# A change to a kernel

A Trainium2 kernel in Tile for eight cores. Each change is traced through the code before it is run; then its result is given, and at the end why.

## The inputs

From the reference program:

~~~python
D_MODEL = 1024
BATCH = 1
SEQ = 2048
DEPTH = 1
HEAD_DIM = 64
D_MIX = D_MODEL
D_RWKV = D_MIX // 2
D_FOX = D_MIX - D_RWKV
H_RWKV = D_RWKV // HEAD_DIM
H_FOX = D_FOX // HEAD_DIM
DECAY_LORA = 64
AAA_LORA = 64
Q_BLOCK = 128
NORM_EPS = 1e-6
GN_EPS = 64e-5
RW_COLS = 3 * D_RWKV + DECAY_LORA + AAA_LORA
FOX_COLS = 3 * D_FOX + H_FOX
GATE_COLS = D_MIX
D_IN_PROJ = RW_COLS + FOX_COLS + GATE_COLS
kernel_name = "hymba_rwkv7_fox_hybrid"
_first_inputs = setup_float32
_narrow_inputs = setup_float32
~~~

The reference program's inputs, by name, type and shape, before any split over the cores:

~~~text
x: bfloat16 [1, 2048, 1024]
norm_g: bfloat16 [1, 1024]
w_in: bfloat16 [1, 1024, 4232]
rw_mu: bfloat16 [1, 1664]
rw_w_up: bfloat16 [1, 64, 512]
rw_w0: bfloat16 [1, 512]
rw_a_up: bfloat16 [1, 64, 512]
rw_a0: bfloat16 [1, 512]
rw_k_k: bfloat16 [1, 512]
rw_k_a: bfloat16 [1, 512]
rw_r_k: bfloat16 [1, 8, 64]
rw_gn_g: bfloat16 [1, 512]
rw_gn_b: bfloat16 [1, 512]
fox_q_g: bfloat16 [1, 64]
fox_k_g: bfloat16 [1, 64]
fox_b_f: bfloat16 [1, 8]
w_out: bfloat16 [1, 1024, 1024]
final_g: bfloat16 [1024]
~~~

## The kernel

This version passes the check below.

~~~python
import math
from itertools import zip_longest
import numpy as np
import ml_dtypes
import concourse.bass as bass
import concourse.tile as tile
from concourse import mybir
F32 = mybir.dt.float32
BF = mybir.dt.bfloat16
ACT = mybir.ActivationFunctionType
ALU = mybir.AluOpType
AX = mybir.AxisListType
GROUPS = [list(range(8))]
NEG = -1.0e30
def input_shard_spec():
    every = ("core_a", "core_b", "hbm")
    spec = {nm: (None, every) for nm in ("rw_w0", "rw_a0", "rw_k_k", "rw_k_a", "rw_gn_g", "rw_gn_b")}
    spec["rw_r_k"] = (None, every, None)
    spec["rw_w_up"] = (None, None, every)
    spec["rw_a_up"] = (None, None, every)
    return spec
def _constants():
    i = np.arange(128)
    eye = np.eye(128)
    same = (i[:, None] // 64) == (i[None, :] // 64)
    s = (i % 64)[:, None]
    t = np.arange(64)[None, :]
    cols = {}
    cols["ident"] = eye
    cols["ones"] = same * 1.0
    cols["mq"] = np.where(i[None, :] > i[:, None], NEG, 0.0)
    cols["mk"] = np.where(i[None, :] < i[:, None], NEG, 0.0)
    cols["swap"] = np.roll(eye, 64, axis=1)
    cols["center"] = eye - same / 64.0
    strict = (s < t) * 1.0
    incl = (s <= t) * 1.0
    cols["m4"] = np.concatenate([strict, incl, strict, incl], 1)
    cols["eye2"] = (t == s) * 1.0
    def level(row, col, l):
        return ((row >> (l + 1)) == (col >> (l + 1))) & (((row >> l) & 1) == 1) & (((col >> l) & 1) == 0)
    cols["l0"] = level(s, t, 0) * 1.0
    for l in range(6):
        cols["lt%d" % l] = level(t, s, l) * 1.0
    where, at, parts = {}, 0, []
    for k, v in cols.items():
        where[k] = (at, v.shape[1])
        at += v.shape[1]
        parts.append(v)
    return np.concatenate(parts, 1).astype(np.float32), where
def kernel(tc, ins, outs):
    nc = tc.nc
    out = outs[0]
    x = ins["x"]
    w_in = ins["w_in"]
    const_np, where = _constants()
    ncol = const_np.shape[1]
    ctab = nc.inline_tensor(const_np.astype(ml_dtypes.bfloat16), name="ctab")
    ftab_np = np.zeros((128, 144), np.float32)
    ftab_np[0:8, 0:8] = np.triu(np.ones((8, 8)), 1)
    ftab_np[0:8, 8:16] = 1.0
    i128 = np.arange(128)
    ftab_np[:, 16:144] = (i128[:, None] % 64) == (i128[None, :] % 64)
    ftab = nc.inline_tensor(ftab_np, name="ftab")
    WARM = 12
    mtab_np = np.ones((8, 4), np.float32)
    mtab_np[0, 0] = 0.0
    mtab = nc.inline_tensor(mtab_np, name="mtab")
    from contextlib import ExitStack
    with ExitStack() as es:
        cp = es.enter_context(tc.sbuf_pool(name="cp", bufs=1))
        wk = es.enter_context(tc.sbuf_pool(name="wk", bufs=2))
        pa = es.enter_context(tc.psum_pool(name="pa", bufs=4))
        psc = es.enter_context(tc.psum_pool(name="psc", bufs=3))
        po = es.enter_context(tc.psum_pool(name="po", bufs=1))
        hpb = es.enter_context(tc.sbuf_pool(name="hpb", bufs=1))
        mid = tc.sbuf_pool(name="mid", bufs=1)
        mp_ = mid.__enter__()
        def T2(name):
            return mp_.tile([128, 1024], BF, name=name)
        early = tc.sbuf_pool(name="early", bufs=1)
        ep_ = early.__enter__()
        def PA(shape=(128, 512), dt=F32):
            return pa.tile(list(shape), dt, name="pa_t", tag="pa")
        def SC(shape=(128, 512), dt=F32):
            return psc.tile(list(shape), dt, name="ps_t", tag="ps")
        pid = nc.partition_id()
        E_ = mybir.EngineType
        man0 = tc.manual_schedule(engines={E_.PE, E_.Activation, E_.DVE, E_.Pool, E_.SP})
        man0.__enter__()
        hp = [hpb.tile([128, 8, 8, 128], BF, name="hp%d" % b, tag="hp%d" % b) for b in range(2)]
        hl = hpb.tile([128, 8, 2, 2, 64], BF, name="hl", tag="hl")
        f_all = cp.tile([8, 256], F32, name="f_all")
        cm0 = tc.collective(replica_groups=GROUPS, shared_outs=[h[:] for h in hp] + [hl[:], f_all[:]], sems=4)
        cc = cm0.__enter__()
        idn = cp.tile([128, 256], BF, name="idn")
        consts = cp.tile([128, ncol - 256], BF, name="consts")
        def C(k):
            a, n = where[k]
            return idn[:, a:a + n] if a < 256 else consts[:, a - 256:a - 256 + n]
        xa = ep_.tile([128, 2, 1024], BF, name="xa")
        xe = ep_.tile([4, 1024], BF, name="xe")
        def load_x(eng, j, q):
            eng.dma_start(out=xa[q * 64:q * 64 + 64, j, :], in_=x[0, bass.ds(pid * 64 + (j * 2 + q) * 512, 64), :])
        def load_xe(eng, b):
            eng.dma_start(out=xe[b:b + 1, :], in_=x[0, bass.ds(pid * 64 + (b * 512 - 1) if b else (pid * 64 + 511) & 511, 1), :])
        ngr = cp.tile([8, 128], BF, name="ngr")
        rows = cp.tile([12, 64], BF, name="rows")
        wl = ep_.tile([128, 8, 136], BF, name="wl")
        wv = w_in[0].rearrange("(k p) c -> p k c", p=128)
        wt = cp.tile([128, 8, 512], BF, name="wt")
        xm = cp.tile([4, 1], F32, name="xm")
        bfv = cp.tile([8, 1], BF, name="bfv")
        nc.scalar.preload_act_table_set("exp_and_others")
        nc.scalar.dma_start(out=idn[:], in_=ctab[:, 0:256])
        nc.sync.dma_start(out=ngr[:], in_=ins["norm_g"][0, :].rearrange("(k p) -> k p", p=128))
        load_x(nc.sync, 0, 0)
        load_x(nc.scalar, 0, 1)
        nc.sync.dma_start(out=wl[:, :, 0:128], in_=wv[:, :, 1536:1664])
        load_x(nc.scalar, 1, 0)
        load_x(nc.sync, 1, 1)
        nc.scalar.dma_start(out=wl[:, :, 128:136], in_=wv[:, :, 3200:3208])
        load_xe(nc.gpsimd, 0)
        load_xe(nc.gpsimd, 1)
        load_xe(nc.gpsimd, 2)
        load_xe(nc.gpsimd, 3)
        nc.sync.dma_start(out=rows[3:5, :], in_=ins["rw_mu"][0, 1536:1664].rearrange("(i c) -> i c", i=2))
        nc.sync.dma_start(out=rows[0:3, :], in_=ins["rw_mu"][0, 0:1536].rearrange("(i c) -> i c", i=3)[:, bass.ds(pid * 64, 64)])
        nc.sync.dma_start(out=xm[:], in_=mtab[bass.ds(pid, 1), :].rearrange("o (p c) -> (o p) c", c=1))
        for n, nm in enumerate(("rw_k_k", "rw_k_a", "rw_r_k", "rw_w0", "rw_a0", "fox_q_g", "fox_k_g")):
            src = ins[nm][0, :, :] if nm == "rw_r_k" else ins[nm][0:1, :]
            (nc.sync if n % 2 else nc.gpsimd).dma_start(out=rows[5 + n:6 + n, :], in_=src)
        offs = [0, 512, 1024, 2688, 3208, 3720, 1664, 2176]
        def load_w(eng, s):
            eng.dma_start(out=wt[:, :, s * 64:s * 64 + 64], in_=wv[:, :, bass.ds(pid * 64 + offs[s], 64)])
        wup = cp.tile([128, 64], BF, name="wup")
        load_w(nc.sync, 1)
        load_w(nc.sync, 0)
        load_w(nc.sync, 2)
        nc.sync.dma_start(out=wup[0:64, :], in_=ins["rw_w_up"][0])
        nc.sync.dma_start(out=wup[64:128, :], in_=ins["rw_a_up"][0])
        nc.sync.dma_start(out=bfv[:], in_=ins["fox_b_f"][0, :].rearrange("(p o) -> p o", o=1))
        ft = cp.tile([128, 144], F32, name="ft")
        gnr = cp.tile([128, 2, 64], BF, name="gnr")
        eps6 = cp.tile([128, 5], F32, name="eps6")
        for i, v in enumerate((1e-6, 64e-5, -0.5, 10.0 * math.log(2.0), 1e-30)):
            nc.vector.memset(eps6[:, i:i + 1], v)
        qa = cp.tile([128, 2048], BF, name="qa")
        ka = cp.tile([128, 2048], BF, name="ka")
        nc.vector.memset(qa[64:128, :], 0.0)
        nc.vector.memset(ka[64:128, :], 0.0)
        nc.vector.memset(qa[64:67, :], 1.0)
        raw, mix = {}, {}
        for nm in ("r", "k", "v"):
            raw[nm] = mp_.tile([128, 2, 514], BF, name="raw_" + nm)
            nc.vector.memset(raw[nm][0:64, 0, 1:2], 0.0)
            mix[nm] = cp.tile([128, 1024], BF, name="mix_" + nm)
        vfs = cp.tile([128, 1024], BF, name="vfs")
        thw = mp_.tile([128, 16, 66], F32, name="thw")
        nc.vector.memset(thw[:, :, 0:2], 0.0)
        rst = mp_.tile([128, 8, 66], BF, name="rst")
        nc.vector.memset(rst[:], 1.0)
        nc.vector.memset(rst[:, :, 0:2], 0.0)
        tha = T2("tha")
        cs = mp_.tile([128, 16, 66], F32, name="cs")
        ep = mp_.tile([128, 16, 66], BF, name="ep")
        em = mp_.tile([128, 16, 64], BF, name="em")
        ar = cp.tile([128, 2, 16, 64], BF, name="ar")
        nb = cp.tile([128, 16, 64], BF, name="nb")
        kt = cp.tile([128, 16, 64], BF, name="kt")
        rp = cp.tile([128, 16, 64], BF, name="rp")
        ect = cp.tile([128, 16], F32, name="ect")
        kp = cp.tile([128, 1024], BF, name="kp")
        rh = cp.tile([128, 16, 2, 64], BF, name="rh")
        nbt = cp.tile([128, 16, 64], BF, name="nbt")
        ktt = cp.tile([128, 16, 64], BF, name="ktt")
        vt = cp.tile([128, 16, 64], BF, name="vt")
        va = cp.tile([128, 16, 65], BF, name="va")
        nc.vector.memset(va[:, :, 64:65], 2.0)
        am = cp.tile([128, 16, 4, 64], BF, name="am")
        wu = cp.tile([128, 16, 2, 64], BF, name="wu")
        rpr = cp.tile([128, 16, 64], BF, name="rpr")
        qq = cp.tile([128, 16, 64], BF, name="qq")
        one8 = mp_.tile([8, 4, 64], F32, name="one8")
        nc.vector.memset(one8[:], 1.0)
        nc.vector.memset(one8[:, :, 0:1], 0.0)
        cex = cp.tile([8, 8], F32, name="cex")
        nc.vector.memset(cex[:], 0.0)
        zt = cp.tile([128, 128], BF, name="zt")
        nc.vector.memset(zt[:], 0.0)
        pv = PA((128, 8), BF)
        nc.tensor.transpose(pv[:], ngr[:], C("ident")[0:8, 0:8])
        ng = cp.tile([128, 8], F32, name="ng")
        nc.vector.tensor_copy(ng[:], pv[:])
        ss = cp.tile([128, 3], F32, name="ss")
        rs = cp.tile([128, 3], F32, name="rs")
        rt = cp.tile([128, 3], F32, name="rt")
        own = [ep_.tile([128, 8, 128], BF, name="own%d" % b) for b in range(2)]
        own_l = ep_.tile([128, 2, 2, 64], BF, name="own_l")
        f_own = ep_.tile([8, 2, 2, 64], F32, name="f_own")
        bf32 = cp.tile([8, 1], F32, name="bf32")
        vec = cp.tile([128, 9], F32, name="vec")
        omu = cp.tile([128, 4], F32, name="omu")
        V = lambda i: vec[:, i:i + 1]
        he = ep_.tile([128, 8, 4], BF, name="he")
        pes = ep_.tile([128, 4], F32, name="pes")
        def norm_sq(n, src, i):
            sq = wk.tile([128, 1024], BF, name="sq", tag="sq", bufs=1)
            nc.scalar.activation(sq[0:n], src, ACT.Square, accum_out=ss[0:n, i:i + 1])
        def norm_rs(n, i):
            nc.vector.tensor_scalar(rt[0:n, i:i + 1], ss[0:n, i:i + 1], 1.0 / 1024, 1e-6, ALU.mult, ALU.add)
            nc.gpsimd.tensor_tensor(rs[0:n, i:i + 1], rt[0:n, i:i + 1], eps6[0:n, 2:3], ALU.pow)
        def own_scale(j):
            nc.vector.tensor_scalar_mul(xa[:, j, :], xa[:, j, :], rs[:, j:j + 1])
        def own_tr(j, k0):
            pt = PA((128, 4, 128), BF)
            for k in range(4):
                nc.tensor.transpose(pt[:, k, :], xa[:, j, (k0 + k) * 128:(k0 + k + 1) * 128], C("ident"))
            nc.vector.tensor_tensor(own[j][:, k0:k0 + 4, :], pt[:], ng[:, k0:k0 + 4].unsqueeze(2).to_broadcast([128, 4, 128]), ALU.mult)
        low_done = []
        def own_low(j):
            pl = PA((128, 2, 64))
            for k in range(8):
                nc.tensor.matmul(pl[:], wl[:, k, 0:128], own[j][:, k, :], start=(k == 0), stop=(k == 7))
            lm = wk.tile([128, 2, 64], F32, name="lm", tag="lm")
            nc.scalar.activation(lm[:], pl[:], ACT.Copy, scale=omu[:, 3:4])
            nc.vector.scalar_tensor_tensor(lm[:, :, 1:64], pl[:, :, 0:63], V(3), lm[:, :, 1:64], ALU.mult, ALU.add)
            nc.vector.scalar_tensor_tensor(lm[:, :, 0], pes[:, 2 * j:2 * j + 2], V(3), lm[:, :, 0], ALU.mult, ALU.add)
            nc.scalar.activation(own_l[0:64, j], lm[0:64], ACT.Tanh)
            low_done.append(nc.vector.tensor_copy(own_l[64:128, j], lm[64:128]))
        def own_f(j):
            pf = PA((8, 128))
            for k in range(8):
                nc.tensor.matmul(pf[:], wl[:, k, 128:136], own[j][:, k, :], start=(k == 0), stop=(k == 7))
            nc.vector.tensor_scalar_add(f_own[:, j], pf[:].rearrange("p (q t) -> p q t", q=2), bf32[:])
        norm_sq(128, xa[:, 0, :], 0)
        norm_sq(128, xa[:, 1, :], 1)
        norm_sq(4, xe[:], 2)
        norm_rs(128, 0)
        own_scale(0)
        own_tr(0, 0)
        norm_rs(128, 1)
        own_tr(0, 4)
        own_scale(1)
        norm_rs(4, 2)
        nc.vector.tensor_mul(rs[0:4, 2:3], rs[0:4, 2:3], xm[:])
        nc.vector.tensor_scalar_mul(xe[:], xe[:], rs[0:4, 2:3])
        pv = PA((128, 12))
        for h in range(2):
            nc.tensor.matmul(pv[h * 64:h * 64 + 64, :], rows[0:12, :], C("ident")[0:12, 0:12], start=True, stop=True)
        nc.vector.tensor_copy(vec[0:64, 3:4], pv[0:64, 3:4])
        nc.vector.tensor_copy(vec[64:128, 3:4], pv[64:128, 4:5])
        nc.vector.tensor_copy(vec[:, 0:3], pv[:, 0:3])
        nc.vector.tensor_copy(vec[:, 4:9], pv[:, 5:10])
        nc.vector.tensor_scalar(omu[:], vec[:, 0:4], -1.0, 1.0, ALU.mult, ALU.add)
        own_tr(1, 0)
        own_tr(1, 4)
        pt = PA((128, 8, 4), BF)
        for k in range(8):
            nc.tensor.transpose(pt[:, k, :], xe[:, k * 128:(k + 1) * 128], C("ident")[0:4, 0:4])
        nc.vector.tensor_tensor(he[:], pt[:], ng[:].unsqueeze(2).to_broadcast([128, 8, 4]), ALU.mult)
        ple = PA((128, 4))
        for k in range(8):
            nc.tensor.matmul(ple[:], wl[:, k, 0:128], he[:, k, :], start=(k == 0), stop=(k == 7))
        nc.vector.tensor_copy(pes[:], ple[:])
        own_low(0)
        own_low(1)
        gate_t = cp.tile([1, 64], BF, name="gate_t")
        nc.sync.dma_start(out=gate_t[:], in_=own_l[0:1, 1, 1, :])
        nc.sync.dma_start(out=consts[:], in_=ctab[:, 256:])
        nc.vector.tensor_copy(bf32[:], bfv[:])
        own_f(0)
        own_f(1)
        load_w(nc.sync, 6)
        load_w(nc.sync, 7)
        load_w(nc.sync, 3)
        load_w(nc.sync, 4)
        load_w(nc.sync, 5)
        nc.sync.dma_start(out=ft[:], in_=ftab[:])
        nc.sync.dma_start(out=gnr[:, 0, :], in_=ins["rw_gn_g"][0, :].partition_broadcast(128))
        nc.sync.dma_start(out=gnr[:, 1, :], in_=ins["rw_gn_b"][0, :].partition_broadcast(128))
        pt_ = cp.tile([128, 16, 2, 64], BF, name="pt_")
        H = cp.tile([128, 32, 64], BF, name="H")
        def send(b):
            return cc.remote_dma_broadcast_einops(
                hp[b][:].rearrange("p r k t -> p r (k t)"), own[b][:].rearrange("p k t -> p (k t)"),
                remote_sem=cc.sems[b], repeat="R p c -> S p R c")
        send(0)
        nc.gpsimd.memset(pt_[:], 0.0)
        nc.gpsimd.memset(H[:], 0.0)
        nc.gpsimd.memset(ka[64:70, :], 1.0)
        cc.remote_dma_broadcast_einops(
            hl[:].rearrange("p r j q t -> p r (j q t)"), own_l[:].rearrange("p j q t -> p (j q t)"),
            remote_sem=cc.sems[2], repeat="R p c -> S p R c")
        send(1)
        inc = cc.remote_dma_broadcast_einops(f_all[:], f_own[:].rearrange("p j q t -> p (j q t)"), remote_sem=cc.sems[3], rearrange="R S c -> S R c")
        cc.wait_inc(cc.sems[0], 16, acquire=[hp[0][:]])
        cc.wait_inc(cc.sems[2], 16, acquire=[hl[:]])
        cc.wait_inc(cc.sems[3], inc, acquire=[f_all[:]])
        cc.wait_inc(cc.sems[1], 16, acquire=[hp[1][:]])
        cm0.__exit__(None, None, None)
        hv = cp.tile([128, 9], F32, name="hv")
        nc.vector.tensor_scalar_mul(hv[:], vec[:], 0.5)
        oka = cp.tile([128, 1], F32, name="oka")
        nc.vector.tensor_scalar(oka[:], V(5), -0.5, 1.0, ALU.mult, ALU.add)
        gq = cp.tile([128, 1], F32, name="gq")
        nc.vector.tensor_copy(gq[64:128], pv[64:128, 11:12])
        nc.vector.tensor_scalar_mul(gq[0:64], pv[0:64, 10:11], 0.125)
        lam = 0.5 * math.exp(-0.5)
        def proj2(s, j):
            p = PA()
            for k in range(8):
                for h in range(2):
                    nc.tensor.matmul(p[h * 64:h * 64 + 64, :], wt[:, k, s * 64:s * 64 + 64], hp[j][:, :, k, h * 64:h * 64 + 64], start=(k == 0), stop=(k == 7))
            return p
        qk = {}
        def projqk(b):
            p = SC()
            q = b % 2
            for k in range(8):
                nc.tensor.matmul(p[:], wt[:, k, 384:512], hp[b // 2][:, :, k, q * 64:q * 64 + 64], start=(k == 0), stop=(k == 7))
            s2 = wk.tile([128, 512], BF, name="s2", tag="b2")
            nc.scalar.activation(s2[:], p[:], ACT.Square)
            qk[b] = p, s2
        def qknorm(b):
            p, s2 = qk[b]
            pn = PA()
            nc.tensor.matmul(pn[:], C("ones"), s2[:], start=True, stop=True)
            ms = wk.tile([128, 512], F32, name="ms", tag="f4", bufs=4)
            nc.scalar.activation(ms[:], pn[:], ACT.Ln, scale=1.0 / 64, bias=eps6[:, 0:1])
            rn = wk.tile([128, 512], F32, name="rn", tag="f4", bufs=4)
            nc.scalar.activation(rn[:], ms[:], ACT.Exp, scale=-0.5)
            bs = slice(b * 512, (b + 1) * 512)
            nc.vector.scalar_tensor_tensor(qa[0:64, bs], p[0:64, :], gq[0:64], rn[0:64, :], ALU.mult, ALU.mult)
            nc.vector.scalar_tensor_tensor(ka[0:64, bs], p[64:128, :], gq[64:128], rn[64:128, :], ALU.mult, ALU.mult)
        def projraw(nm, s, j):
            p = proj2(s, j)
            rw_ = raw[nm]
            nc.scalar.copy(rw_[:, j, 2:514], p[:])
        def mixd(nm, s, j):
            rw_ = raw[nm]
            ms_ = mix[nm][:, j * 512:(j + 1) * 512]
            nc.vector.tensor_scalar_mul(ms_, rw_[:, j, 2:514], omu[:, s:s + 1])
            nc.vector.tensor_copy(rw_[64:128, j, 1:2], rw_[0:64, j, 513:514])
            if j:
                nc.vector.tensor_copy(rw_[0:64, 1, 1:2], rw_[64:128, 0, 513:514])
            nc.vector.scalar_tensor_tensor(ms_, rw_[:, j, 1:513], V(s), ms_, ALU.mult, ALU.add)
        def projv(j):
            p = proj2(3, j)
            nc.scalar.copy(vfs[:, j * 512:(j + 1) * 512], p[:])
        thbs = {}
        def wa(b):
            pw = PA()
            for h in range(2):
                nc.tensor.matmul(pw[h * 64:h * 64 + 64, :], wup[0:64, :], hl[0:64, :, b, h, :], start=True, stop=True)
            thb = wk.tile([128, 512], F32, name="thb", tag="f4", bufs=4)
            nc.scalar.activation(thb[:], pw[:], ACT.Tanh, scale=0.5, bias=hv[:, 7:8])
            thbs[b] = thb
            pw2 = PA()
            for h in range(2):
                nc.tensor.matmul(pw2[h * 64:h * 64 + 64, :], wup[64:128, :], hl[64:128, :, b, h, :], start=True, stop=True)
            nc.scalar.activation(tha[:, b * 512:(b + 1) * 512], pw2[:], ACT.Tanh, scale=0.5, bias=hv[:, 8:9])
        def wa_d(b):
            js = slice(b * 8, b * 8 + 8)
            nc.vector.tensor_scalar_add(thw[:, js, 2:66], thbs[b][:].rearrange("p (c t) -> p c t", t=64), 1.0)
            nc.vector.tensor_tensor_scan(
                cs[:, js].rearrange("p c t -> p (c t)"), rst[:].rearrange("p c t -> p (c t)"), thw[:, js].rearrange("p c t -> p (c t)"), 0.0, ALU.mult, ALU.add)
        def decays(j):
            js = slice(j * 8, j * 8 + 8)
            nc.scalar.activation(ep[:, js], cs[:, js], ACT.Exp, scale=-lam)
            nc.scalar.activation(em[:, js], cs[:, js, 2:66], ACT.Exp, scale=lam)
        HT = lambda name: wk.tile([128, 512], BF, name=name, tag=name, bufs=1)
        half_ = {}
        c3 = lambda a: a.rearrange("p (c t) -> p c t", t=64)
        def kkprep(j):
            kkr = HT("kkr")
            k2 = HT("k2")
            nc.vector.tensor_scalar_mul(kkr[:], mix["k"][:, j * 512:(j + 1) * 512], V(4))
            nc.vector.tensor_mul(k2[:], kkr[:], kkr[:])
            half_[j] = kkr, k2
        def kkprep2(j):
            kf = HT("kf")
            nc.vector.tensor_scalar(kf[:], tha[:, j * 512:(j + 1) * 512], hv[:, 5:6], oka[:], ALU.mult, ALU.add)
            nc.vector.tensor_mul(kp[:, j * 512:(j + 1) * 512], mix["k"][:, j * 512:(j + 1) * 512], kf[:])
        kkn = {}
        def kknorm(j):
            kkr, k2 = half_[j]
            pn = PA()
            nc.tensor.matmul(pn[:], C("ones"), k2[:], start=True, stop=True)
            km = wk.tile([128, 512], F32, name="km", tag="f4", bufs=4)
            nc.scalar.activation(km[:], pn[:], ACT.Ln, scale=float(2 ** 20), bias=eps6[:, 4:5])
            kn = wk.tile([128, 512], F32, name="kn", tag="f4", bufs=4)
            nc.scalar.activation(kn[:], km[:], ACT.Exp, scale=-0.5, bias=eps6[:, 3:4])
            kkn[j] = kn
        def kknorm_b(j):
            kkr, k2 = half_[j]
            kn = kkn[j]
            na = HT("na")
            nc.vector.tensor_scalar(na[:], tha[:, j * 512:(j + 1) * 512], -0.5, -0.5, ALU.mult, ALU.add)
            kk = HT("kk")
            nc.vector.scalar_tensor_tensor(kk[:], kn[:], 1e12, kkr[:], ALU.min, ALU.mult)
            js = slice(j * 8, j * 8 + 8)
            bs = slice(j * 512, (j + 1) * 512)
            nc.vector.tensor_mul(ar[:, 0, js], c3(kk[:]), ep[:, js, 1:65])
            nb0 = HT("nb0")
            nc.vector.tensor_mul(nb0[:], kk[:], na[:])
            nc.vector.tensor_mul(nb[:, js], c3(nb0[:]), em[:, js])
            nc.vector.tensor_mul(ar[:, 1, js], c3(mix["r"][:, bs]), ep[:, js, 2:66])
            nc.vector.tensor_mul(kt[:, js], c3(kp[:, bs]), em[:, js])
            for h in range(2):
                T0 = j * 8 + h * 4
                for par in range(2):
                    nc.gpsimd.tensor_copy(rp[par * 64:par * 64 + 64, T0:T0 + 4, :], ar[h * 64:h * 64 + 64, 1, j * 8 + par:j * 8 + 8:2, :])
                    q = 1 - par
                    nc.gpsimd.tensor_copy(ect[q * 64:q * 64 + 64, T0:T0 + 4], ep[h * 64:h * 64 + 64, j * 8 + par:j * 8 + 8:2, 65])
        half = lambda d: d.rearrange("p (h m) c -> p m h c", h=2)
        def tok(j, src, dst, eng):
            p = PA((128, 4, 128), BF)
            for m in range(4):
                nc.tensor.transpose(p[:, m, :], src(j * 4 + m), C("ident"))
            eng(half(dst[:, j * 8:j * 8 + 8]), p[:].rearrange("p m (h c) -> p m h c", h=2))
        flat = lambda a: (lambda m: a[:, 2 * m:2 * m + 2, :].rearrange("p c t -> p (c t)"))
        plain = lambda a: (lambda m: a[:, m * 128:(m + 1) * 128])
        def tok_vt(j):
            p = PA((128, 4, 128))
            for m in range(4):
                nc.tensor.matmul(p[:, m, :], plain(mix["v"])(j * 4 + m), C("center"), start=True, stop=True)
            nc.scalar.copy(half(vt[:, j * 8:j * 8 + 8]), p[:].rearrange("p m (h c) -> p m h c", h=2))
        def tok_va(j):
            tok(j, plain(vfs), va[:, :, 0:64], nc.scalar.copy)
        def tok_rh(j):
            tok(j, flat(ar[:, 0]), rh[:, :, 0, :], nc.scalar.copy)
        def tok_nb(j):
            tok(j, flat(nb), nbt[:], nc.scalar.copy)
        def tok_kt(j):
            tok(j, flat(kt), ktt[:], nc.scalar.copy)
        fa = mp_.tile([8, 256], F32, name="fa")
        dd = fa[:].rearrange("p (b t) -> p b t", b=4)
        fb = mp_.tile([8, 256], F32, name="fb")
        fc = mp_.tile([8, 4, 64], F32, name="fc")
        dp = mp_.tile([8, 3, 256], BF, name="dp")
        off = cp.tile([8, 4], F32, name="off")
        lastdma = []
        def fgate_a():
            nc.scalar.activation(fa[:], f_all[:], ACT.Abs)
            nc.scalar.activation(fa[:], fa[:], ACT.Exp, scale=-1.0)
            nc.scalar.activation(fa[:], fa[:], ACT.Ln, bias=1.0)
            nc.gpsimd.tensor_scalar_min(fb[:], f_all[:], 0.0)
            nc.gpsimd.tensor_sub(fb[:], fa[:], fb[:])
            nc.vector.tensor_tensor_scan(fc[:].rearrange("p b t -> p (b t)"), one8[:].rearrange("p b t -> p (b t)"), fb[:], 0.0, ALU.mult, ALU.add)
            nc.vector.tensor_copy(cex[:, 4:8], fc[:, :, 63])
            for b in range(3):
                nc.vector.tensor_add(cex[:, b + 1:b + 2], cex[:, b:b + 1], cex[:, 4 + b:5 + b])
        def fgate_b():
            pc = PA((8, 4))
            nc.tensor.matmul(pc[:], ft[0:8, 0:8], cex[:, 4:8], start=True, stop=False)
            nc.tensor.matmul(pc[:], ft[0:8, 8:16], cex[:, 0:4], start=False, stop=True)
            nc.vector.tensor_copy(off[:], pc[:])
            nc.gpsimd.tensor_add(dd, fc[:], off[:].unsqueeze(2).to_broadcast([8, 4, 64]))
            ddf = fa[:]
            for i in range(3):
                nc.gpsimd.tensor_copy(dp[:, i, :], ddf)
                if i < 2:
                    nc.gpsimd.tensor_sub(ddf, ddf, dp[:, i, :])
            for i in range(3):
                for b in range(4):
                    lastdma.append(nc.sync.dma_start(
                        out=ka[64 + i:65 + i, b * 512:(b + 1) * 512].rearrange("o (r t) -> o r t", t=64),
                        in_=dp[:, i, b * 64:(b + 1) * 64]))
        def chunks(T):
            j, h, m = T // 8, (T % 8) // 4, T % 4
            for par in range(2):
                yield par, j * 8 + 2 * m + par, slice(h * 64, h * 64 + 64), slice(par * 64, par * 64 + 64)
        m4 = C("m4").rearrange("p (g t) -> p g t", t=64)
        b8 = lambda k: C(k).unsqueeze(1).to_broadcast([128, 8, 64])
        def group(g):
            gs = slice(g * 8, g * 8 + 8)
            for n, T0 in enumerate(range(g * 8, g * 8 + 8, 2)):
                p = PA((128, 2, 4, 64))
                for i in range(2):
                    for par, c, hsl, psl in chunks(T0 + i):
                        nc.tensor.matmul(p[psl, i, 0:2, :], nb[hsl, c, :], ar[hsl, :, c, :], start=True, stop=True)
                        nc.tensor.matmul(p[psl, i, 2:4, :], kt[hsl, c, :], ar[hsl, :, c, :], start=True, stop=True)
                m44 = m4.unsqueeze(1).to_broadcast([128, 2, 4, 64])
                if n % 2:
                    at = wk.tile([128, 2, 4, 64], BF, name="at", tag="at", bufs=1)
                    nc.scalar.copy(at[:], p[:])
                    nc.vector.tensor_tensor(am[:, T0:T0 + 2], at[:], m44, ALU.mult)
                else:
                    nc.vector.tensor_tensor(am[:, T0:T0 + 2], p[:], m44, ALU.mult)
                yield
            A = wk.tile([128, 8, 64], BF, name="A", tag="tm")
            for i0 in (0, 4):
                p = PA((128, 4, 64))
                for i in range(4):
                    for par, c, hsl, psl in chunks(g * 8 + i0 + i):
                        nc.tensor.matmul(p[psl, i, :], ar[hsl, 0, c, :], nb[hsl, c, :], start=True, stop=True)
                nc.vector.tensor_tensor(A[:, i0:i0 + 4], p[:], C("l0").unsqueeze(1).to_broadcast([128, 4, 64]), ALU.mult)
            X = wk.tile([128, 8, 64], BF, name="X", tag="X", bufs=4)
            XT = wk.tile([128, 8, 64], BF, name="XT", tag="XT", bufs=4)
            nc.vector.tensor_tensor(X[:], A[:], b8("eye2"), ALU.add)
            cts = {}
            for l in range(1, 6):
                ct = wk.tile([128, 8, 64], BF, name="ct%d" % l, tag="ct%d" % l, bufs=2)
                eng = nc.vector if l < 3 else nc.gpsimd
                eng.tensor_tensor(ct[:], am[:, gs, 0, :], b8("lt%d" % l), ALU.mult)
                cts[l] = ct
                if l == 1:
                    tm = wk.tile([128, 8, 64], BF, name="tm", tag="tm")
                    nc.vector.tensor_tensor(tm[:], am[:, gs, 0, :], b8("lt0"), ALU.mult)
                    nc.vector.tensor_tensor(XT[:], tm[:], b8("eye2"), ALU.add)
            yield
            p = PA((128, 8, 64))
            for i in range(8):
                T = g * 8 + i
                for par, c, hsl, psl in chunks(T):
                    nc.tensor.matmul(p[psl, i, :], am[psl, T, 2, :], vt[psl, T, :], start=True, stop=True)
            nc.scalar.copy(rh[:, gs, 1, :], p[:])
            for l in range(1, 6):
                yield
                ct = cts[l]
                pz = PA((128, 8, 64))
                for i in range(8):
                    for par, c, hsl, psl in chunks(g * 8 + i):
                        nc.tensor.matmul(pz[psl, i, :], ct[psl, i, :], X[psl, i, :], start=True, stop=True)
                Z = wk.tile([128, 8, 64], BF, name="Z", tag="Z")
                nc.scalar.copy(Z[:], pz[:])
                yield
                p2 = PA((128, 8, 64))
                for i in range(8):
                    for par, c, hsl, psl in chunks(g * 8 + i):
                        nc.tensor.matmul(p2[psl, i, :], Z[psl, i, :], XT[psl, i, :], start=True, stop=True)
                if l < 5:
                    p1 = PA((128, 8, 64))
                    for psl in (slice(0, 64), slice(64, 128)):
                        nc.tensor.matmul(p1[psl], C("eye2")[psl], X[psl], start=True, stop=False)
                    for i in range(8):
                        for par, c, hsl, psl in chunks(g * 8 + i):
                            nc.tensor.matmul(p1[psl, i, :], XT[psl, i, :], Z[psl, i, :], start=False, stop=(i == 7))
                    Xn = wk.tile([128, 8, 64], BF, name="Xn", tag="X", bufs=4)
                    nc.scalar.copy(Xn[:], p1[:])
                    X = Xn
                XTn = wk.tile([128, 8, 64], BF, name="XTn", tag="XT", bufs=4)
                nc.vector.tensor_tensor(XTn[:], p2[:], XT[:], ALU.add)
                XT = XTn
            yield
            for i0 in range(0, 8, 4):
                p = PA((128, 4, 2, 64))
                for i in range(4):
                    T = g * 8 + i0 + i
                    for par, c, hsl, psl in chunks(T):
                        nc.tensor.matmul(p[psl, i, :, :], XT[psl, i0 + i, :], rh[psl, T, :, :], start=True, stop=True)
                nc.scalar.copy(wu[:, g * 8 + i0:g * 8 + i0 + 4], p[:])
            yield
            p = PA((128, 8, 64))
            for i in range(8):
                T = g * 8 + i
                for par, c, hsl, psl in chunks(T):
                    nc.tensor.matmul(p[psl, i, :], wu[psl, T, 0, :], nbt[psl, T, :], start=True, stop=True)
            for par in range(2):
                psl = slice(par * 64, par * 64 + 64)
                nc.vector.tensor_tensor(pt_[psl, gs, 1 - par, :], p[psl], C("eye2")[psl].unsqueeze(1).to_broadcast([64, 8, 64]), ALU.add)
            p = PA((128, 8, 64))
            for i in range(8):
                T = g * 8 + i
                for par, c, hsl, psl in chunks(T):
                    nc.tensor.matmul(p[psl, i, :], nbt[psl, T, :], wu[psl, T, 1, :], start=True, stop=False)
                    nc.tensor.matmul(p[psl, i, :], ktt[psl, T, :], vt[psl, T, :], start=False, stop=True)
            nc.scalar.copy(qq[:, gs], p[:])
            p = PA((128, 8, 64))
            for i in range(8):
                T = g * 8 + i
                for par, c, hsl, psl in chunks(T):
                    nc.tensor.matmul(p[psl, i, :], wu[psl, T, 0, :], am[psl, T, 1, :], start=True, stop=True)
            nc.vector.tensor_tensor(rpr[:, gs], p[:], rp[:, gs], ALU.add)
        man0.__exit__(None, None, None)
        man = tc.manual_schedule(engines={E_.PE, E_.Activation, E_.DVE})
        man.__enter__()
        warm = PA()
        for i in range(WARM):
            nc.tensor.matmul(warm[:], C("ident"), own[1][:, 0:4, :], start=True, stop=True)
        G0, G1_ = group(0), group(1)
        def go(gen, n=1):
            for _ in range(n):
                next(gen, None)
        projraw("k", 1, 0)
        mixd("k", 1, 0)
        kkprep(0)
        wa(0)
        wa_d(0)
        wa(1)
        projraw("r", 0, 0)
        nc.scalar.preload_act_table_set("natural_log_exp_and_others")
        kknorm(0)
        mixd("r", 0, 0)
        kkprep2(0)
        decays(0)
        kknorm_b(0)
        projraw("v", 2, 0)
        projraw("k", 1, 1)
        go(G0, 5)
        mixd("v", 2, 0)
        tok_vt(0)
        wa_d(1)
        decays(1)
        projraw("r", 0, 1)
        mixd("k", 1, 1)
        kkprep(1)
        go(G0, 2)
        kkprep2(1)
        kknorm(1)
        mixd("r", 0, 1)
        go(G0)
        kknorm_b(1)
        go(G0)
        projqk(0)
        go(G0)
        tok_rh(0)
        go(G0)
        go(G1_)
        go(G0)
        projraw("v", 2, 1)
        go(G1_)
        go(G0)
        go(G1_)
        fgate_a()
        nc.vector.tensor_scalar_mul(gnr[:], gnr[:], 0.5)
        go(G0)
        go(G1_)
        tok_nb(0)
        go(G0)
        go(G1_)
        qknorm(0)
        go(G0)
        mixd("v", 2, 1)
        tok_kt(0)
        tok_vt(1)
        go(G0)
        go(G1_)
        projqk(1)
        go(G0)
        go(G1_)
        fgate_b()
        go(G1_)
        qknorm(1)
        go(G1_)
        projqk(2)
        go(G1_)
        qknorm(2)
        go(G1_)
        projqk(3)
        go(G1_)
        qknorm(3)
        nc.scalar.preload_act_table_set("exp_and_others")
        man.__exit__(None, None, None)
        early.__exit__(None, None, None)
        mid.__exit__(None, None, None)
        lp = es.enter_context(tc.sbuf_pool(name="late", bufs=1, reuse_waits="tile"))
        yt = lp.tile([128, 16, 128], BF, name="yt")
        sgt = lp.tile([128, 16, 128], BF, name="sgt")
        G1 = lp.tile([128, 16, 64], BF, name="G1")
        B1 = lp.tile([128, 16, 64], BF, name="B1")
        bon = lp.tile([128, 16], F32, name="bon")
        rkp = lp.tile([128, 1024], BF, name="rkp")
        vb = lp.tile([128, 16, 64], BF, name="vb")
        gp = [lp.tile([128, 4, 128], BF, name="gp%d" % i) for i in range(2)]
        for g_ in gp:
            nc.gpsimd.memset(g_[:], 0.0)
            nc.gpsimd.memset(g_[:, :, 0:3], 1.0)
        man = tc.manual_schedule(engines={mybir.EngineType.PE})
        man.__enter__()
        def chain():
            for cg in range(31):
                T, par = cg // 2, cg % 2
                q = 1 - par
                qsl = slice(q * 64, q * 64 + 64)
                p = PA((128, 64))
                nc.tensor.matmul(p[:], C("swap"), qq[:, T, :], start=True, stop=(cg == 0))
                if cg:
                    nc.tensor.matmul(p[:], pt_[:, T, :, :], H[:, cg, :], start=False, stop=True)
                nc.scalar.activation(H[qsl, cg + 1, :], p[qsl, :], ACT.Copy, scale=ect[qsl, T:T + 1])
                yield
        def bonus():
            nc.gpsimd.tensor_mul(rkp[:], mix["r"][:], kp[:])
            nc.gpsimd.tensor_scalar(rkp[:], rkp[:], V(6), None, ALU.mult)
            p = SC((128, 8, 128), BF)
            for m in range(8):
                nc.tensor.transpose(p[:, m, :], mix["v"][:, m * 128:(m + 1) * 128], C("ident"))
            for j in range(2):
                nc.scalar.copy(half(vb[:, j * 8:j * 8 + 8]), p[:, j * 4:j * 4 + 4].rearrange("p m (h c) -> p m h c", h=2))
            pb = SC((128, 8, 2))
            for m in range(8):
                nc.tensor.matmul(pb[:, m, :], rkp[:, m * 128:(m + 1) * 128], C("ones")[:, 0:128:64], start=True, stop=True)
            nc.vector.tensor_scalar_mul(
                bon[:].rearrange("p (j h m) -> p j m h", j=2, h=2), pb[:].rearrange("p (j m) h -> p j m h", j=2), 0.5)
        def gates(b):
            p = PA((128, 4, 128))
            q, j = b % 2, b // 2
            for i in range(4):
                if i:
                    yield
                for k in range(8):
                    for e in range(2):
                        nc.tensor.matmul(p[e * 64:e * 64 + 64, i, :], hp[j][:, 2 * i + e, k, q * 64:q * 64 + 64], wt[:, k, 256:384], start=(k == 0), stop=(k == 7))
            th = wk.tile([128, 4, 128], F32, name="th", tag="f4", bufs=4)
            nc.scalar.activation(th[:], p[:], ACT.Tanh, scale=0.5)
            bs = slice(b * 4, b * 4 + 4)
            nc.vector.scalar_tensor_tensor(sgt[:, bs, :], th[:], 1.0, p[:], ALU.add, ALU.mult)
            nc.gpsimd.tensor_tensor(G1[:, bs], sgt[:, bs, 0:64], gnr[:, 0, :].unsqueeze(1).to_broadcast([128, 4, 64]), ALU.mult)
            t1 = wk.tile([128, 4, 64], F32, name="tb", tag="tb", bufs=1)
            nc.gpsimd.tensor_tensor(t1[:], vb[:, bs], bon[:, bs].unsqueeze(2).to_broadcast([128, 4, 64]), ALU.mult)
            nc.gpsimd.tensor_tensor(t1[:], t1[:], gnr[:, 1, :].unsqueeze(1).to_broadcast([128, 4, 64]), ALU.add)
            nc.gpsimd.tensor_tensor(B1[:, bs], t1[:], sgt[:, bs, 0:64], ALU.mult)
        def fox_max(G):
            mp = wk.tile([128, 4, 4], F32, name="mp", tag="mp")
            if G < 3:
                nc.vector.memset(mp[:], NEG)
            for i4 in range(4):
                i = G * 4 + i4
                for kb in range(G + 1):
                    n = 512 if kb < G else (i4 + 1) * 128
                    p = psc.tile([128, 512], F32, name="ps_t", tag="ps")
                    nc.tensor.matmul(p[:, :n], qa[:, i * 128:(i + 1) * 128], ka[:, kb * 512:kb * 512 + n], start=True, stop=(kb < G))
                    if kb == G:
                        nc.tensor.matmul(p[:, n - 128:n], C("ident"), C("mq"), start=False, stop=True)
                    nc.vector.reduce_max(mp[:, i4, kb:kb + 1], p[:, :n], AX.X)
                    yield
            gm = wk.tile([128, 4], F32, name="gm", tag="gm")
            nc.vector.tensor_reduce(gm[:], mp[:], AX.X, ALU.max, negate=True)
            g_ = gp[G % 2]
            for i in range(3):
                nc.vector.tensor_copy(g_[:, :, 3 + i], gm[:])
                if i < 2:
                    nc.vector.tensor_sub(gm[:], gm[:], g_[:, :, 3 + i])
            yield
            p = psc.tile([128, 512], F32, name="pg_t", tag="ps")
            for i4 in range(4):
                nc.tensor.matmul(p[:, i4 * 128:(i4 + 1) * 128], g_[:, i4, :], C("ident"), start=True, stop=True)
            nc.vector.tensor_copy(qa[64:70, G * 512:(G + 1) * 512], p[0:6, :])
        def fox_out(G):
            acc = po.tile([128, 4, 65], F32, name="po_t", tag="po")
            nj = 4 * G + 4
            nc.tensor.matmul(acc[:], zt[:], va[:, 0:4, :], start=True, stop=False)
            es_ = {}
            LAG = 2
            for j in range(nj + LAG):
                if j < nj:
                    q0 = max(0, j - 4 * G) * 128
                    p = PA() if G else SC()
                    diag = j >= 4 * G
                    nc.tensor.matmul(p[:, q0:512], ka[:, j * 128:(j + 1) * 128], qa[:, G * 512 + q0:(G + 1) * 512], start=True, stop=not diag)
                    if diag:
                        nc.tensor.matmul(p[:, q0:q0 + 128], C("ident"), C("mk"), start=False, stop=True)
                    e = wk.tile([128, 512], BF, name="e", tag="e", bufs=4)
                    nc.scalar.activation(e[:, q0:512], p[:, q0:512], ACT.Exp)
                    es_[j] = e
                jj = j - LAG
                if jj >= 0:
                    e = es_.pop(jj)
                    for i4 in range(max(0, jj - 4 * G), 4):
                        nc.tensor.matmul(acc[:, i4, :], e[:, i4 * 128:(i4 + 1) * 128], va[:, jj, :], start=False, stop=(jj == nj - 1 and i4 == 3))
                if j < nj + LAG - 1:
                    yield
            rl = wk.tile([128, 4, 1], F32, name="rl", tag="rl")
            nc.vector.reciprocal(rl[:], acc[:, :, 64:65])
            gs = slice(G * 4, G * 4 + 4)
            if G == 3:
                for i in range(4):
                    nc.vector.scalar_tensor_tensor(yt[:, 12 + i, 64:128], acc[:, i, 0:64], rl[:, i], sgt[:, 12 + i, 64:128], ALU.mult, ALU.mult)
                return
            ob = lp.tile([128, 4, 64], BF, name="ob%d" % G)
            obs[G] = ob
            nc.vector.tensor_tensor(ob[:], acc[:, :, 0:64], rl[:].to_broadcast([128, 4, 64]), ALU.mult)
        obs = {}
        def fox_gate(G):
            gs = slice(G * 4, G * 4 + 4)
            nc.vector.tensor_tensor(yt[:, gs, 64:128], obs[G][:], sgt[:, gs, 64:128], ALU.mult)
        def rw_out(b):
            bs = slice(b * 4, b * 4 + 4)
            p = PA((128, 4, 64))
            for i in range(4):
                T = b * 4 + i
                for par in range(2):
                    psl = slice(par * 64, par * 64 + 64)
                    o = p[psl, i, :]
                    nc.tensor.matmul(o, am[psl, T, 3, :], vt[psl, T, :], start=True, stop=False)
                    nc.tensor.matmul(o, am[psl, T, 1, :], wu[psl, T, 1, :], start=False, stop=False)
                    nc.tensor.matmul(o, rpr[psl, T, :], H[psl, 2 * T + par, :], start=False, stop=True)
            y2 = wk.tile([128, 4, 64], F32, name="y2", tag="y2")
            nc.scalar.activation(y2[:], p[:], ACT.Square)
            vr = wk.tile([128, 4, 1], F32, name="vr", tag="vr")
            nc.vector.tensor_reduce(vr[:, :, 0], y2[:], AX.X, ALU.add)
            nc.vector.tensor_scalar(vr[:], vr[:], 1.0 / 64, 64e-5, ALU.mult, ALU.add)
            nc.gpsimd.tensor_tensor(vr[:], vr[:], eps6[:, 2:3].unsqueeze(1).to_broadcast([128, 4, 1]), ALU.pow)
            yn = wk.tile([128, 4, 64], BF, name="yn", tag="yn")
            nc.vector.tensor_tensor(yn[:], p[:], vr[:].to_broadcast([128, 4, 64]), ALU.mult)
            nc.vector.tensor_tensor(yn[:], yn[:], G1[:, bs], ALU.mult)
            nc.vector.tensor_tensor(yt[:, bs, 0:64], yn[:], B1[:, bs], ALU.add)
        wo = lp.tile([128, 8, 1024], BF, name="wo")
        xr = lp.tile([128, 4, 512], BF, name="xr")
        fg = lp.tile([128, 512], BF, name="fg")
        with tc.issue_after(lastdma[-1].ins):
            nc.sync.dma_start(out=wo[0:64], in_=ins["w_out"][0, 0:512, :].rearrange("(r p) d -> p r d", p=64))
            nc.sync.dma_start(out=wo[64:128], in_=ins["w_out"][0, 512:1024, :].rearrange("(r p) d -> p r d", p=64))
            for d in range(2):
                ds = slice(d * 64, d * 64 + 64)
                nc.sync.dma_start(out=xr[ds], in_=x[0].rearrange("(b n) c -> n b c", b=4)[bass.ds(pid * 64, 64), :, d * 512:(d + 1) * 512])
                nc.sync.dma_start(out=fg[ds, :], in_=ins["final_g"][d * 512:(d + 1) * 512].partition_broadcast(64))
        og = {}
        ya_all = hpb.tile([128, 4, 8, 64], BF, name="ya_all", tag="hl")
        yas = [ya_all[:, b] for b in range(4)]
        tcc = []
        def tailA(b):
            p = PA((128, 4, 128), BF)
            for i in range(4):
                nc.tensor.transpose(p[:, i, :], yt[:, b * 4 + i, :], C("ident"))
            yo = wk.tile([128, 8, 64], BF, name="yo", tag="yo")
            nc.vector.tensor_copy(yo[:].rearrange("p s t -> p (s t)"), p[:].rearrange("p i t -> p (i t)"))
            cc = tcc[0]
            inc = cc.remote_dma_broadcast_einops(yas[b], yo[:], remote_sem=cc.sems[b], rearrange="R p S t -> S p R t")
            cc.wait_inc(cc.sems[b], inc, acquire=[yas[b]])
        def tailB(b):
            ya = yas[b]
            p = PA()
            nc.tensor.matmul(p[:], C("ident"), xr[:, b, :], start=True, stop=False)
            for r in range(8):
                for d in range(2):
                    nc.tensor.matmul(p[d * 64:d * 64 + 64, :], ya[:, r, :], wo[:, r, d * 512:(d + 1) * 512], start=False, stop=(r == 7))
            sq = wk.tile([128, 1024], BF, name="sq", tag="sq", bufs=1)
            fs = wk.tile([128, 1], F32, name="fs", tag="fs")
            nc.scalar.activation(sq[:, 0:512], p[:], ACT.Square, accum_out=fs[:])
            tst[b] = (p, fs)
        tst = {}
        def tailC(b):
            res, fs = tst[b]
            pf = PA((128, 1))
            nc.tensor.matmul(pf[:], ft[:, 16:144], fs[:], start=True, stop=True)
            fr = wk.tile([128, 1], F32, name="fr", tag="fr")
            nc.vector.tensor_scalar(fr[:], pf[:], 1.0 / 1024, 1e-6, ALU.mult, ALU.add)
            nc.gpsimd.tensor_tensor(fr[:], fr[:], eps6[:, 2:3], ALU.pow)
            oo = wk.tile([128, 512], BF, name="oo", tag="b2")
            o = og[b]
            cc = tcc[0]
            nh = 2 if b == 3 else 1
            w = 512 // nh
            for h in range(nh):
                hs = slice(h * w, h * w + w)
                nc.vector.scalar_tensor_tensor(oo[:, hs], res[:, hs], fr[:], fg[:, hs], ALU.mult, ALU.mult)
                inc = cc.remote_dma_broadcast_einops(o[h], oo[:, hs], remote_sem=cc.sems[4 + b + h], repeat="R p c -> S p R c")
            for h in range(nh):
                cc.wait_inc(cc.sems[4 + b + h], inc, acquire=[o[h]])
                for d in range(2):
                    (nc.sync if d else nc.scalar).dma_start(
                        out=out[0, b * 512:(b + 1) * 512, d * 512 + h * w:d * 512 + (h + 1) * w].rearrange("(r t) c -> t r c", r=8),
                        in_=o[h][d * 64:d * 64 + 64])
        def open_tail():
            for h in range(2):
                t = hpb.tile([128, 8, 8, 128], BF, name="og%d" % h, tag="hp%d" % h)
                v = t[:].rearrange("p r k t -> p (r k t)")
                for e in range(2):
                    b = 2 * h + e
                    n = 2 if b == 3 else 1
                    og[b] = [v[:, e * 4096 + i * (4096 // n):e * 4096 + (i + 1) * (4096 // n)].rearrange("p (r c) -> p r c", r=8) for i in range(n)]
            cm = tc.collective(replica_groups=GROUPS, shared_outs=[ya_all[:]] + [o for b in range(4) for o in og[b]], sems=9)
            tcc.append(es.enter_context(cm))
        def run(gen):
            for _ in gen:
                pass
        def steps(gen, n):
            for _ in range(n):
                next(gen, None)
        ch, m0, o0, m1, m2, o1 = chain(), fox_max(0), fox_out(0), fox_max(1), fox_max(2), fox_out(1)
        gt = [gates(b) for b in range(4)]
        units = [lambda: tok_rh(1), lambda: steps(m0, 2), lambda: projv(0), lambda: bonus(), lambda: steps(m0, 3), lambda: run(gt[0]), lambda: tok_nb(1), lambda: run(m0), lambda: tok_kt(1),
                 lambda: run(gt[1]), lambda: tok_va(0), lambda: steps(m1, 2), lambda: steps(o0, 2), lambda: steps(m1, 2), lambda: steps(o0, 2), lambda: steps(m1, 2), lambda: run(o0),
                 lambda: steps(m1, 2)]
        for n, u in enumerate(units):
            if n % 2 == 0 or n > 9:
                next(G1_, None)
            steps(ch, 1)
            u()
        run(G1_)
        steps(m1, 1)
        steps(ch, 1)
        projv(1)
        steps(ch, 1)
        run(gt[2])
        run(m1)
        steps(ch, 1)
        tok_va(1)
        steps(m2, 1)
        for i in range(14):
            steps(ch, 1)
            if i < 12:
                steps(m2, 1)
            if i >= 2:
                steps(o1, 1)
        run(ch)
        run(o1)
        run(gt[3])
        run(m2)
        m3, o2, o3 = fox_max(3), fox_out(2), fox_out(3)
        def dummies(n):
            wz = PA()
            for i in range(n):
                nc.tensor.matmul(wz[:], C("ident"), wo[:, 0, 0:512], start=True, stop=True)
        def pairs(n):
            for i in range(n):
                steps(m3, 1)
                steps(o2, 1)
        steps(m3, 2)
        rw_out(0)
        pairs(3)
        rw_out(1)
        pairs(2)
        fox_gate(0)
        fox_gate(1)
        open_tail()
        pairs(1)
        rw_out(2)
        pairs(1)
        tailA(0)
        pairs(2)
        tailA(1)
        pairs(2)
        tailB(0)
        steps(m3, 2)
        steps(o2, 1)
        steps(m3, 1)
        steps(o2, 1)
        steps(m3, 1)
        run(o2)
        tailB(1)
        fox_gate(2)
        tailC(0)
        run(m3)
        rw_out(3)
        steps(o3, 4)
        tailA(2)
        steps(o3, 2)
        tailC(1)
        steps(o3, 4)
        tailB(2)
        steps(o3, 5)
        tailC(2)
        run(o3)
        dummies(4)
        tailA(3)
        dummies(9)
        tailB(3)
        tailC(3)
        man.__exit__(None, None, None)
~~~

## The check

Each version is built for the chip and then run in the instruction-level simulator with its race detector on. The run must end, and the outputs must be finite and agree with the reference within bounds. A version can fail by a data race, a semaphore race, a deadlock, NaN or inf, wrong values, a read of memory that it has not written, or a refusal by the build. The simulator fills memory that was never written with NaN and refuses most reads of bytes that still belong to an earlier tile. Tile gives a tile its slot at its first write; tiles of one tag take their slots in the order in which the code first writes them, while other ready work may be reordered; a deadlock over slots is found when the kernel is built.

## Change 1, to the kernel above

~~~diff
--- before.py
+++ after.py
@@ -508,15 +508,15 @@
                     tm = wk.tile([128, 8, 64], BF, name="tm", tag="tm")
                     nc.vector.tensor_tensor(tm[:], am[:, gs, 0, :], b8("lt0"), ALU.mult)
                     nc.vector.tensor_tensor(XT[:], tm[:], b8("eye2"), ALU.add)
-            yield
-            p = PA((128, 8, 64))
-            for i in range(8):
-                T = g * 8 + i
-                for par, c, hsl, psl in chunks(T):
-                    nc.tensor.matmul(p[psl, i, :], am[psl, T, 2, :], vt[psl, T, :], start=True, stop=True)
-            nc.scalar.copy(rh[:, gs, 1, :], p[:])
             for l in range(1, 6):
                 yield
+                if l == 4:
+                    p = PA((128, 8, 64))
+                    for i in range(8):
+                        T = g * 8 + i
+                        for par, c, hsl, psl in chunks(T):
+                            nc.tensor.matmul(p[psl, i, :], am[psl, T, 2, :], vt[psl, T, :], start=True, stop=True)
+                    nc.scalar.copy(rh[:, gs, 1, :], p[:])
                 ct = cts[l]
                 pz = PA((128, 8, 64))
                 for i in range(8):
@@ -598,27 +598,27 @@
         projraw("v", 2, 0)
         projraw("k", 1, 1)
         go(G0, 5)
-        mixd("v", 2, 0)
-        tok_vt(0)
+        projraw("r", 0, 1)
         wa_d(1)
         decays(1)
-        projraw("r", 0, 1)
         mixd("k", 1, 1)
         kkprep(1)
-        go(G0, 2)
-        kkprep2(1)
+        go(G0)
+        projqk(0)
         kknorm(1)
         mixd("r", 0, 1)
-        go(G0)
+        kkprep2(1)
+        go(G0)
+        mixd("v", 2, 0)
         kknorm_b(1)
         go(G0)
-        projqk(0)
-        go(G0)
+        tok_vt(0)
         tok_rh(0)
         go(G0)
-        go(G1_)
-        go(G0)
         projraw("v", 2, 1)
+        go(G0)
+        go(G1_)
+        go(G0)
         go(G1_)
         go(G0)
         go(G1_)
~~~

### Trace

1. The diff, hunk by hunk.
 - Hunk 1 edits `group`. One `yield` goes, and the block that fills `rh[:, gs, 1, :]` (tag "pa", reads `am` and `vt`) moves into the l loop under `if l == 4`.
 - Hunk 2 reorders the top-level calls. `projraw("r", 0, 1)`, `projqk(0)` and `kkprep2(1)` change place, as do `mixd("v", 2, 0)`, `tok_vt(0)` and `projraw("v", 2, 1)`. The `go(G0)` and `go(G1_)` calls around them are regrouped. Tags touched by the moves include "pa", "ps", "f4", "b2" and the single-buffer HT tags.

2. Segments of `group`, where one `next` runs one segment.
 - Before, there are 4 yields in the am loop, 1 after the ct block, 10 in the l loop and 2 around wu. That is 17 yields and 18 segments: 17 is wu and 18 is the final one (pt_, qq, rpr).
 - After, there are 4 + 10 + 2 = 16 yields and 17 segments.
 - Segments 1 to 4 are am. Segment 5 is A, X and ct, and runs on to the first yield of l=1. Segment 6 is Z of l=1 and 7 is its p2.
 - Segments 8 to 11 cover l=2 and l=3. Segment 12 is the moved rh block plus Z of l=4, and 13 is its p2.
 - Segments 14 and 15 are l=5, 16 is wu, and 17 is the final one. Every call that assumed a segment number has to be recounted.

3. G0 under the new calls.
 - `go(G0, 5)` reaches 5. Then come 6 after `kkprep(1)`, 7 after `kkprep2(1)`, 8 after `kknorm_b(1)`, 9 after `tok_rh(0)`, 10 and 11 after `projraw("v", 2, 1)`, and 12 just before the third G1 call.
 - Segment 12 reads `vt[psl, T, :]` for T 0..7. `tok_vt(0)` ran before segment 9, and it followed `mixd("v", 2, 0)`, which followed `projraw("v", 2, 0)`. This closes.
 - Segment 13 follows `fgate_a`, 14 follows `tok_nb(0)`, 15 follows `qknorm(0)`, 16 follows `tok_vt(1)` and 17 follows `projqk(1)`.
 - Segment 16 reads `rh` columns 0 and 1, written by `tok_rh(0)` and segment 12. Segment 17 reads `nbt` and `ktt` for T 0..7, written by `tok_nb(0)` and `tok_kt(0)`. G0 is complete.

4. Do the moved calls find their sources?
 - `mixd("k", 1, 1)` reads raw k of j=1, from `projraw("k", 1, 1)` before the hunk.
 - `mixd("r", 0, 1)` follows `projraw("r", 0, 1)`.
 - `kknorm_b(1)` needs `tha` (from `wa(1)`), `ep` and `em` (from `decays(1)`), `kp` (from `kkprep2(1)`) and `kkn[1]` (from `kknorm(1)`). All are earlier.
 - `projqk(0)` reads `hp[0]` and `wt` columns 384:512, available since the collective and the loads. Closed.

5. Can the slots deadlock under the manual order?
 - Tag "f4" has 4 slots: thb0, thb1, km0, kn0. Then km1 takes thb0's and kn1 takes km0's; `wa_d(1)`, the last reader of thb1, precedes `kknorm(1)`.
 - Tag "ps" has 3 slots, and the score tile of `projqk(0)` waits for `qknorm(0)` with no other "ps" tile in between.
 - Tag "XT" has 4 slots. G0 makes indices 0..4 by segment 13, G1 makes index 5 in its segment 5, and G0 makes index 6 in its segment 15. G1 makes indices 7 to 10 after G0 ends, so the wu reads of index 6 come before any of them reuses its slot.
 - Tag "X": G1's first tile is index 5 and takes the slot of index 1, whose reads ended at l=2. No cycle appears.

6. G1 under the new calls.
 - Call 1 follows `projraw("v", 2, 1)` and G0's segment 10, well after `kknorm_b(1)`, so `nb`, `kt` and `ar` for c 8..15 exist.
 - Calls 2 and 3 end the hunk. Call 4 follows `fgate_a`, 5 follows `tok_nb(0)`, 6 follows `tok_vt(1)`, 7 precedes `fgate_b`, 8 follows it, 9 follows `qknorm(1)`, 10 follows `projqk(2)`, 11 follows `qknorm(2)` and 12 follows `projqk(3)`.
 - Call 12 is the moved rh block plus Z of l=4; it reads `vt` for T 8..15, written by `tok_vt(1)` before call 6. Closed.
 - Twelve calls are made before the first `man.__exit__`, as before the change.

7. The rest of G1 is driven by the unchanged units loop: `if n % 2 == 0 or n > 9: next(G1_, None)`, then `steps(ch, 1)`, then `u()`.
 - n=0 runs segment 13, then `tok_rh(1)`.
 - n=2 runs 14 and n=4 runs 15.
 - n=6 runs 16, which is wu. It reads `rh` for T 8..15, column 0 from n=0 and column 1 from call 12, so it closes. Then unit 6 runs `tok_nb(1)`.
 - n=8 runs 17, the final segment, and only then unit 8, `tok_kt(1)`.
 - In the old numbering n=8 ran segment 17 (wu), and the final segment came at n=10, after `tok_kt(1)`.

8. Question: does the final segment at n=8 read something that unit 8 has yet to write?
 - It holds `nc.tensor.matmul(p[psl, i, :], ktt[psl, T, :], vt[psl, T, :], start=False, stop=True)` with T = 8 + i, so it reads `ktt` entries 8..15.
 - The only writer of those is `tok(1, flat(kt), ktt[:], nc.scalar.copy)`, with destination `dst[:, j * 8:j * 8 + 8]`, that is 8:16 at j=1.
 - `tok_kt(0)` writes only 0:8, and no memset touches `ktt`.
 - `ktt` comes from `cp`, bufs=1, under its own name, so no older tile left data there.
 - `nbt` for T 8..15 was written at n=6, so only `ktt` is short.

9. Could scheduling put the copy first? Dependencies follow the traced order. The copy of `tok_kt(1)` is traced after the matmuls that read the same bytes, so it is ordered as a write after a read. PE is held in manual order as well. The early read therefore occurs on every schedule, and as an ordered pair it is no race.

10. What follows the read: the bytes hold the simulator's NaN fill, and the product goes into p, into `qq[:, gs]` for T 8..15, and through `chain` from cg=16 into H.

11. Weighing. Slot order, the G0 inputs and the moved top-level calls all close. The removed yield brings G1 one segment forward in a units loop left unchanged, so `ktt[:, 8:16]` is read before its first write. This is certain on every schedule and is met before any output is compared. The forecast is a read of never-written memory, with NaN as its visible trace.

Verdict before the run: it reads memory that it has not written, or goes out of bounds (chance of passing: 3 in 100).

### Result

The version read memory that it had not written, or went out of bounds.

~~~text
concourse.bass_interp.WorkerFailure: Worker process crashed during simulation: 1 (exit code 1), 2 (exit code 1), 3 (exit code 1), 4 (exit code 1), 5 (exit code 1), 6 (exit code 1), 7 (exit code 1), 8 (exit code 1)
Worker 1 raised RuntimeError: Attempt to read data for sbuf tensor ktt_214 (id: 47) accessed memory that's uninitialized
(The other workers' errors are in this exception's `raised`, and on stderr.)
~~~

## Trying a fix

Steps 7 and 8 found it: `ktt_214` is `ktt`, whose entries 8..15 segment 17 of `group(1)` reads at n=8, before unit 8. The removed `yield` set it off. Swapping units 7 and 8 writes them first and keeps the shorter `group`.

~~~diff
--- before.py
+++ after.py
@@ -871,5 +871,5 @@
         ch, m0, o0, m1, m2, o1 = chain(), fox_max(0), fox_out(0), fox_max(1), fox_max(2), fox_out(1)
         gt = [gates(b) for b in range(4)]
-        units = [lambda: tok_rh(1), lambda: steps(m0, 2), lambda: projv(0), lambda: bonus(), lambda: steps(m0, 3), lambda: run(gt[0]), lambda: tok_nb(1), lambda: run(m0), lambda: tok_kt(1),
+        units = [lambda: tok_rh(1), lambda: steps(m0, 2), lambda: projv(0), lambda: bonus(), lambda: steps(m0, 3), lambda: run(gt[0]), lambda: tok_nb(1), lambda: tok_kt(1), lambda: run(m0),
                  lambda: run(gt[1]), lambda: tok_va(0), lambda: steps(m1, 2), lambda: steps(o0, 2), lambda: steps(m1, 2), lambda: steps(o0, 2), lambda: steps(m1, 2), lambda: run(o0),
                  lambda: steps(m1, 2)]
~~~

`tok_kt(1)` now runs at n=7, so segment 17 at n=8 finds `nbt` and `ktt` 8..15 written. `run(m0)` at n=8 still precedes `o0` at n=12, which reads the `qa` rows it writes. `tok_kt(1)` draws on "pa" and `m0` on "ps", so the swap closes no slot cycle. No tile is added. The remaining risk is a fault in the reordered first phase that the early read hid; its slots and inputs close on recount. Chance of passing: 93 in 100.

The patched version passed the check.

The run confirms that the swap of units 7 and 8 cures the fault and that the reordered first phase passes the simulator's check; the patched version was not run on a chip. Nothing of the change is given up: `group` keeps its 17 segments and the moved calls stay. The swap makes the final segment depend on `tok_kt(1)`, as it must; on PE, whose order is manual, the rest of `m0` now also comes after that segment. No other place needs mending.

## Why change 1 failed

The rule that decides the case is that dependencies follow the traced order: a read traced before its only writer does not wait for that writer, and here the simulator refused it. Before the change, the eighteenth segment protected these lines by putting the final segment on n=10. A chip would be expected to multiply whatever bytes SBUF held there into `qq`, and so into the recurrent state, giving wrong values.

The trace in hindsight. Steps 7 and 8 decided it; their counts hold, and the patched version, which changes only the order of two units, passed. In step 5, "G1 makes indices 7 to 10 after G0 ends" stops one short: l=1 to 5 of G1 make five "XT" tiles from its segment 7 on, called after segment 17 of G0, so they are indices 7 to 11. The conclusion stands, since wu of G0 still reads index 6 before any of them takes that slot. Step 10's spread of NaN into `qq` and H, and step 11's "with NaN as its visible trace", did not happen: the simulator refused the read itself, and the message is the visible trace.

To carry over. When a `yield` is removed from or added to a generator that other code advances by counted `next` calls, recount the segment at every call, including unchanged loops far below, and check that each segment's inputs are written by then.
